# Layer with gated recurrence, biased attention, and a two-expert-per-token routed mixture

A Trainium2 kernel in raw Bass, and a series of changes to it. Each change is traced through the code, then its result is given.

The kernel runs five engine programs that are ordered only by semaphores. A mixer stage projects x with weights split into high and low halves, streams the weight units through the first three slots of a 12-slot ring, and runs a gated recurrence and a causal attention whose results meet in an output projection and a layer norm. A router then writes slot records, and the expert loop gathers rows of x1_dram, multiplies them by gate, up and down weights on PE, and scatters the results into pair_dram. If an expert has more than CAP = 128 rows, an overflow branch repeats this for 48 further turns with ring slots 0 to 5 and ov_rec. A closing loop over four row tiles adds the two weighted pair rows to the scaled x1, normalises, and stores the output.

## The inputs

The reference program's inputs, by name, type and shape:

~~~text
x: float32 [1, 512, 1024]
w_in: float32 [1, 1024, 3584]
t5_bias: float32 [32, 8]
hgrn_lb_logits: float32 [2, 512]
hgrn_norm_w: float32 [1, 512]
w_o: float32 [1, 1024, 1024]
ln1_g: float32 [1, 1024]
ln1_b: float32 [1, 1024]
w_group: float32 [1, 1024, 4]
b_group: float32 [1, 4]
w_expert: float32 [1, 4, 1024, 4]
b_expert: float32 [1, 4, 4]
w_gate: float32 [1, 16, 1024, 512]
w_up: float32 [1, 16, 1024, 512]
w_down: float32 [1, 16, 512, 1024]
ln2_g: float32 [1, 1024]
ln2_b: float32 [1, 1024]
~~~

## The kernel

This version passes the check below. Parts that the changes do not touch are left out, as marked.

~~~python
import math
from contextlib import ExitStack
import numpy as np
import concourse.bass as bass
from concourse import mybir
F32 = mybir.dt.float32
F32R = mybir.dt.float32r
I32 = mybir.dt.int32
U32 = mybir.dt.uint32
ALU = mybir.AluOpType
ACT = mybir.ActivationFunctionType
AX = mybir.AxisListType
P = 128
SEQ, D, WIDTH, HEADS, DH = 512, 1024, 512, 8, 64
T = SEQ // P
KD = D // P
PAIRS = HEADS // 2
CH = 64
NCH = SEQ // CH
N_BUCKETS, MAX_DISTANCE = 32, 128
NG, EPG, NE, DE = 4, 4, 16, 512
NL = NG + NE
LN_EPS, RMS_EPS = 1e-5, 1e-6
ALPHA = 2.0 ** 0.25
SCALE = DH ** -0.5
BIG = 1.0e30
STRIP = SEQ + P
F_FLOOR = 2.0 ** -63
CAP = 128
ROUNDS = SEQ // CAP - 1
PAD_PAIR = 4 * SEQ
UNIT = 2048
RING = 12
WBUF = 3
MIX_RING = 3
BLOCKS = [4, 3, 5, 6, 0, 1, 2]
WIN_UNITS = 2 * len(BLOCKS)
WO_UNITS = 4
MIX_UNITS = WIN_UNITS + WO_UNITS
LEVELS = [32, 16, 8, 4, 2, 1]
GROUPS = 4 * (1 + len(LEVELS))
C_ID, C_TRI, C_ONE = 0, P, 2 * P
C_MASK = 3 * P
C_SCAN = C_MASK + 64 * (1 + len(LEVELS))
C_W4 = C_SCAN + SEQ
C_E16 = C_W4 + 4
C_PAIR = C_E16 + NE
C_PAD = C_PAIR + 4 * T
NC = C_PAD + 2 * NE
# ... lines 50 to 76 left out
def build(nc, t, out, stage):
    with ExitStack() as ctx:
        def sb(name, shape, dt=F32):
            return ctx.enter_context(nc.sbuf_tensor(name, shape, dt))
        def sem(name):
            return ctx.enter_context(nc.semaphore(name))
        def sems(name, n):
            return [sem(f"{name}{i}") for i in range(n)]
        x1_dram = nc.dram_tensor("x1_dram", (SEQ, D), F32).ap()
        pair_dram = nc.dram_tensor("pair_dram", (2 * SEQ, D), F32).ap()
        slot_dram = nc.dram_tensor("slot_dram", (SEQ * NE, 2), I32).ap()
        strip_dram = nc.dram_tensor("strip_dram", (HEADS, STRIP), F32).ap()
# ... lines 89 to 107 left out
        def flat(slot):
            return ring[:, slot, :]
# ... lines 110 to 147 left out
        def o_off(i):
            return P * (i * (i + 1) // 2)
        def p_buf(h, i):
            return flat(10 + h % 2)[:, o_off(i):o_off(i) + P * (i + 1)]
        def pt_buf(h, i):
            if h % 2 == 0:
                return flat(4)[:, o_off(i):o_off(i) + P * (i + 1)]
            if i < 3:
                return flat(10)[:, 1280 + o_off(i):1280 + o_off(i) + P * (i + 1)]
            return flat(4)[:, 1280:1280 + P * (i + 1)]
        def f_pair(i):
            return flat(6 + i)
        lb2 = small[:, 0:8].rearrange("p (r a) -> p r a", r=2)
# ... lines 161 to 180 left out
        def rcol(*shape):
            n = int(np.prod(shape))
            v = rt[:, T * NE + r_at[0]:T * NE + r_at[0] + n]
            r_at[0] += n
            names = "abcd"[:len(shape)]
            return v.rearrange("p (%s) -> p %s" % (" ".join(names), " ".join(names)), **dict(zip(names, shape)))
# ... lines 187 to 191 left out
        psum = ctx.enter_context(nc.psum_tensor("psum", [P, 8, 512], F32))
        s_const, s_x, s_lb, s_small = sem("s_const"), sem("s_x"), sem("s_lb"), sem("s_small")
        s_raw = sems("s_raw", RING)
        s_hi, s_lo, s_used = sem("s_hi"), sem("s_lo"), sem("s_used")
        s_xt, s_xthi, s_xtlo = sem("s_xt"), sem("s_xthi"), sem("s_xtlo")
        s_evac = sem("s_evac")
        s_dve, s_act, s_pool = sem("s_dve"), sem("s_act"), sem("s_pool")
        s_lbready, s_lnf, s_kk, s_scan = sem("s_lbready"), sem("s_lnf"), sem("s_kk"), sem("s_scan")
        s_eb, s_d, s_ed, s_qe, s_ke = sem("s_eb"), sem("s_d"), sem("s_ed"), sem("s_qe"), sem("s_ke")
        s_w, s_zero = sem("s_w"), sem("s_zero")
        s_ket, s_ketok, s_kv, s_state = sem("s_ket"), sem("s_ketok"), sem("s_kv"), sem("s_state")
        s_prod, s_copied, s_abd, s_av = sem("s_prod"), sem("s_copied"), sem("s_abd"), sem("s_av")
        s_sq, s_ms, s_sqrt, s_r, s_gate = sem("s_sq"), sem("s_ms"), sem("s_sqrt"), sem("s_r"), sem("s_gate")
        s_tab, s_strip, s_stripsb, s_stripd, s_strips = sem("s_tab"), sem("s_strip"), sem("s_stripsb"), sem("s_stripd"), sem("s_strips")
        s_score, s_logit, s_prob, s_pt, s_ptsb, s_pv, s_mixa = sem("s_score"), sem("s_logit"), sem("s_prob"), sem("s_pt"), sem("s_ptsb"), sem("s_pv"), sem("s_mixa")
        s_mixt, s_mixthi, s_mixtlo = sem("s_mixt"), sem("s_mixthi"), sem("s_mixtlo")
        s_wo, s_xres, s_ln, s_lnw, s_var, s_std, s_x1 = sem("s_wo"), sem("s_xres"), sem("s_ln"), sem("s_lnw"), sem("s_var"), sem("s_std"), sem("s_x1")
        s_x1out, s_x1t, s_x1tsb, s_logits, s_wr = sem("s_x1out"), sem("s_x1t"), sem("s_x1tsb"), sem("s_logits"), sem("s_wr")
        s_abdfree, s_inter, s_mixr, s_flag = sem("s_abdfree"), sem("s_inter"), sem("s_mixr"), sem("s_flag")
        s_lin, s_rexp, s_mask, s_pos, s_addr = sem("s_lin"), sem("s_rexp"), sem("s_mask"), sem("s_pos"), sem("s_addr")
        s_pads, s_slotw, s_slots = sem("s_pads"), sem("s_slotw"), sem("s_slots")
        s_out, s_eps, s_x1n, s_rneed, s_memz, s_half = sem("s_out"), sem("s_eps"), sem("s_x1n"), sem("s_rneed"), sem("s_memz"), sem("s_half")
        s_gidx, s_sidx, s_st1, s_st2, s_bn, s_lg, s_res = sem("s_gidx"), sem("s_sidx"), sem("s_st1"), sem("s_st2"), sem("s_bn"), sem("s_lg"), sem("s_res")
        s_fw, s_facc, s_fl, s_fn, s_fm = sem("s_fw"), sem("s_facc"), sem("s_fl"), sem("s_fn"), sem("s_fm")
        s_xg = sems("s_xg", 2)
        s_et, s_ethi, s_etlo = sem("s_et"), sem("s_ethi"), sem("s_etlo")
        s_silu, s_h, s_ht, s_hthi, s_htlo = sem("s_silu"), sem("s_h"), sem("s_ht"), sem("s_hthi"), sem("s_htlo")
        s_y = sem("s_y")
        s_yout = sems("s_yout", 2)
        s_ov = {n: sem(f"s_ov_{n}") for n in ("turn", "free", "idx", "w", "xg", "xt", "xtsb", "gu", "silu", "h", "ht", "htsb", "y", "ysb", "yout")}
        s_pairs = sems("s_pairs", T)
        s_xo, s_fin, s_fv, s_fs, s_ft = sem("s_xo"), sem("s_fin"), sem("s_fv"), sem("s_fs"), sem("s_ft")
        w_in = t["w_in"].rearrange("(p k) (b n) -> p k b n", p=P, n=WIDTH)
        w_o = t["w_o"].rearrange("(k p) d -> p k d", p=P)
        wg = t["w_gate"].rearrange("e (p k) f -> e p (k f)", p=P)
        wu = t["w_up"].rearrange("e (p k) f -> e p (k f)", p=P)
        wd = t["w_down"].rearrange("e (p c) d -> e p (c d)", p=P)
        def bank(b, n=512):
            return psum[:, b, 0:n]
        def banks(b, n):
            return psum[:, b:b + n, :].rearrange("p b n -> p (b n)")
        def turned(ap):
            return ap.rearrange("p (n q) -> p n q", q=P)[:, :, ::-1]
        block = ctx.enter_context(nc.Block())
        @block.sync
        def _(sp):
            sp.dma_start(x_tok, t["x"].rearrange("(i p) d -> p i d", p=P)).then_inc(s_x, 16)
            sp.dma_start(cst[:, :], t["c_main"]).then_inc(s_const, 16)
            def mixer_unit(u):
                if u >= MIX_RING:
                    sp.wait_ge(s_lo, u - MIX_RING + 1)
                dst = ring[:, u % MIX_RING, :]
                if u < WIN_UNITS:
                    k = 4 * (u % 2)
                    sp.dma_start(dst.rearrange("p (k n) -> p k n", k=4), w_in[:, k:k + 4, BLOCKS[u // 2], :]).then_inc(s_raw[u % MIX_RING], 16)
                else:
                    k = 2 * (u - WIN_UNITS)
                    sp.dma_start(dst.rearrange("p (k n) -> p k n", k=2), w_o[:, k:k + 2, :]).then_inc(s_raw[u % MIX_RING], 16)
            for u in range(3):
                mixer_unit(u)
            with nc.allow_non_contiguous_dma(reason="a few small parameters"):
                sp.dma_start(lb2, t["hgrn_lb_logits"].rearrange("r (a p) -> p r a", p=P)).then_inc(s_lb, 16)
            sp.dma_start(tab[0:N_BUCKETS, :], t["t5_bias"]).then_inc(s_tab, 16)
            sp.dma_start(rbias[:, 0:NG], t["b_group"].broadcast_to((P, NG))).then_inc(s_small, 16)
            sp.dma_start(rbias[:, NG:NL], t["b_expert"].broadcast_to((P, NE))).then_inc(s_small, 16)
            sp.dma_start(hot, t["c_hot"]).then_inc(s_tab, 16)
            sp.dma_start(nw[:, :], t["hgrn_norm_w"].broadcast_to((P, WIDTH))).then_inc(s_small, 16)
            for u in range(3, 6):
# ... lines 260 to 265 left out
            sp.wait_ge(s_stripd, 16)
            for h in range(HEADS):
                skew = bass.AP(tensor=strip_dram.tensor, offset=h * STRIP, ap=[[1, P], [1, SEQ]])
                sp.dma_start(strips[:, h, :], skew).then_inc(s_strips, 16)
            for u in range(14, MIX_UNITS):
                mixer_unit(u)
            def expert_unit(m, e_g, e_d, slot):
                kind, half = m
                src, e = {"g": (wg, e_g), "u": (wu, e_g), "d": (wd, e_d)}[kind]
                sp.dma_start(ring[:, slot, :], src[bass.ds(e, 1), :, half * UNIT:(half + 1) * UNIT].rearrange("a p n -> (a p) n")).then_inc(s_raw[slot], 16)
# ... lines 276 to 309 left out
                    kind = step[(n - 4) % 6]
                    s = 1 + (n - 4) // 6
                    expert_unit(kind, s + 2 * j, s - 1 + 2 * j, (n + 3) % RING)
            for n in range(12 + 12 * (NE // 2 - 2), 6 * NE):
                s = 1 + (n - 4) // 6
                kind = step[(n - 4) % 6]
                if s == NE:
                    kind = [("d", 0), ("d", 1)][n - (4 + 6 * (NE - 1))]
                sp.wait_ge(s_lo, n + 7)
                expert_unit(kind, s, s - 1, (n + 3) % RING)
            sp.wait_ge(s_flag, 2)
            over = sp.value_load(over_i[0:1, 0:1], min_val=0, max_val=1)
            with sp.If(over > 0):
                for b in range(2):
                    sp.wait_ge(s_yout[b], 16 * (NE // 2))
                ov_slots = slot_dram.rearrange("(r p e) c -> r e p c", p=P, e=NE)
                with sp.Fori(0, ROUNDS) as r:
                    with sp.Fori(0, NE) as e:
                        sp.wait_ge(s_ov["free"], r * NE + e + 1)
                        sp.dma_start(ov_rec[:, :], ov_slots[bass.ds(r + 1, 1), bass.ds(e, 1), :, :].rearrange("a b p c -> (a b p) c")).then_inc(s_ov["idx"], 16)
                        for q in range(6):
                            sp.dma_start(ring[:, q, :], (wg, wu, wd)[q // 2][bass.ds(e, 1), :, (q % 2) * UNIT:(q % 2 + 1) * UNIT].rearrange("a p n -> (a p) n")).then_inc(s_ov["w"], 16)
                sp.wait_ge(s_ov["yout"], 16 * ROUNDS * NE)
            sp.wait_ge(s_lo, MIX_UNITS + 6 * NE)
            sp.dma_start(f_x1, x1_dram.rearrange("(i p) d -> p i d", p=P)).then_inc(s_xo, 16)
            sp.dma_start(f_g, t["ln2_g"].broadcast_to((P, D))).then_inc(s_fw, 16)
            sp.dma_start(f_b, t["ln2_b"].broadcast_to((P, D))).then_inc(s_fw, 16)
            for b in range(2):
                sp.wait_ge(s_yout[b], 16 * (NE // 2))
            for i in range(T):
                sp.dma_start(f_pair(i), pair_dram[i * 2 * P:(i + 1) * 2 * P, :].rearrange("(p k) d -> p (k d)", k=2)).then_inc(s_pairs[i], 16)
            for i in range(T):
                sp.wait_ge(s_fin, i + 1)
                sp.dma_start(out[i * P:(i + 1) * P, :], f_x1[:, i, :]).then_inc(s_out, 16)
            sp.wait_ge(s_out, 16 * T)
        @block.gpsimd
        def _(pool):
            pool.wait_ge(s_small, 16 * 3)
            pool.wait_ge(s_scan, PAIRS)
            b_ch = hb.rearrange("p a (c s) -> p (a c) s", s=CH)
            pool.tensor_tensor(wlev[1].rearrange("p a (c s) -> p (a c) s", s=CH), b_ch,
                               b_ch[:, :, CH - 1:CH].broadcast_to((P, PAIRS * NCH, CH)), ALU.subtract).then_inc(s_d, 1)
            for l, m in enumerate(LEVELS):
                if l == 0:
                    pass
                elif l == 1:
                    pool.wait_ge(s_ket, T)
                else:
                    pool.wait_ge(s_prod, 4 * (l - 1) + 4)
# ... lines 359 to 381 left out
            def gather(e):
                if e >= 2:
                    pool.wait_ge(s_et, e - 1)
                pool.indirect_dma_start(out=xg[:, e % 2, :], out_offset=None, in_=x1_dram,
                                        in_offset=bass.IndirectOffsetOnAxis(ap=slots[:, e, 0:1].bitcast(U32), axis=0)).then_inc(s_xg[e % 2], 16)
            gather(0)
            gather(1)
            for e in range(NE):
                if e + 2 < NE:
                    gather(e + 2)
                pool.wait_ge(s_y, e + 1)
                pool.indirect_dma_start(out=pair_dram, out_offset=bass.IndirectOffsetOnAxis(ap=slots[:, e, 1:2].bitcast(U32), axis=0),
                                        in_=yb[:, e % 2, :], in_offset=None, bounds_check=2 * SEQ - 1, oob_is_err=False).then_inc(s_yout[e % 2], 16)
            for b in range(2):
                pool.wait_ge(s_yout[b], 16 * (NE // 2))
            pool.wait_ge(s_flag, 2)
            over = pool.value_load(over_i[0:1, 0:1], min_val=0, max_val=1)
            with pool.If(over > 0):
                pool.sem_inc(s_ov["free"], 1)
                with pool.Fori(0, ROUNDS * NE) as i:
                    pool.wait_ge(s_ov["idx"], 16 * i + 16)
                    pool.sem_inc(s_ov["turn"], 1)
                    pool.indirect_dma_start(out=xg[:, 0, :], out_offset=None, in_=x1_dram,
                                            in_offset=bass.IndirectOffsetOnAxis(ap=ov_rec[:, 0:1].bitcast(U32), axis=0)).then_inc(s_ov["xg"], 16)
                    pool.wait_ge(s_ov["ysb"], i + 1)
                    pool.sem_inc(s_ov["turn"], 1)
                    pool.indirect_dma_start(out=pair_dram, out_offset=bass.IndirectOffsetOnAxis(ap=ov_rec[:, 1:2].bitcast(U32), axis=0),
                                            in_=yb[:, 0, :], in_offset=None, bounds_check=2 * SEQ - 1, oob_is_err=False).then_inc(s_ov["yout"], 16)
                    pool.wait_ge(s_ov["yout"], 16 * i + 16)
                    pool.sem_inc(s_ov["free"], 1)
            for i in range(T):
                pool.wait_ge(s_fm, i + 1)
                pool.tensor_tensor(f_x1[:, i, :], f_x1[:, i, :], f_b, ALU.add).then_inc(s_fin, 1)
        @block.tensor
        def _(pe):
            def three(dst, lh, ll, rh, rl, first, last, done=None):
                pe.matmul(dst, lh, rh, start=first, stop=False, skip_group_check=True)
                pe.matmul(dst, lh, rl, start=False, stop=False, skip_group_check=True)
                return pe.matmul(dst, ll, rh, start=False, stop=last, skip_group_check=True)
            pe.wait_ge(s_x, 16)
            pe.wait_ge(s_const, 16)
            for k in range(KD):
                for i in range(T):
                    last = pe.transpose(psum[:, k, i * P:(i + 1) * P], x_tok[:, i, k::KD], ident)
                last.then_inc(s_xt, 1)
            def project(n):
                base = 4 * (n % 2)
                by_channel = BLOCKS[n] in (0, 1, 3, 4)
                for u in (2 * n, 2 * n + 1):
                    pe.wait_ge(s_lo, u + 1)
                    w = u % WBUF
                    for kk in range(4):
                        k = 4 * (u % 2) + kk
                        if n == 0:
                            pe.wait_ge(s_xtlo, max(k + 1, 4))
                        for j in range(4):
                            ws = slice(kk * WIDTH + j * P, kk * WIDTH + (j + 1) * P)
                            wr_ = slice(kk * WIDTH, (kk + 1) * WIDTH)
                            ts = slice(j * P, (j + 1) * P)
                            first, last = k == 0, k == KD - 1
                            if by_channel:
                                ins = three(bank(base + j), w_hi[:, w, ws], w_lo[:, w, ws], act_hi[:, k, :], act_lo[:, k, :], first, last)
                            else:
                                ins = three(bank(base + j), act_hi[:, k, ts], act_lo[:, k, ts], w_hi[:, w, wr_], w_lo[:, w, wr_], first, last)
                    ins.then_inc(s_used, 1)
            for n in range(4):
                if n == 1:
                    pe.wait_ge(s_xtlo, KD)
                if n >= 2:
                    pe.wait_ge(s_evac, n - 1)
                if n == 1:
                    pe.wait_ge(s_tab, 32)
                    pe.wait_ge(s_flag, 1)
                    pe.matmul(psum[0:HEADS, 7, 0:512], tab, hot[:, 0:512], start=True, stop=True).then_inc(s_strip, 1)
                    pe.matmul(psum[0:HEADS, 6, 0:P], tab, hot[:, 512:STRIP], start=True, stop=True).then_inc(s_strip, 1)
                    pe.wait_ge(s_stripsb, 2)
                project(n)
            pe.wait_ge(s_ke, 1)
            pe.wait_ge(s_evac, 3)
            for i in range(T):
                if i >= 2:
                    pe.wait_ge(s_ketok, i - 1)
                for a in range(PAIRS):
                    last = pe.transpose(psum[:, 2 + i % 2, a * P:(a + 1) * P], wlev[1][:, a, i * P:(i + 1) * P], ident)
                last.then_inc(s_ket, 1)
            def products(g):
# ... lines 468 to 472 left out
                for hh2 in range(2):
                    a = 2 * pg + hh2
                    for c in range(NCH):
# ... lines 476 to 478 left out
                        else:
                            lhs = rhs = wlev[(lev - 1) % 2][rows, a, cs]
                        o = psum[64 * (c % 2):64 * (c % 2) + 64, g % 2, hh2 * 256 + (c // 2) * CH:hh2 * 256 + (c // 2 + 1) * CH]
                        last = pe.matmul(o, lhs, rhs, start=(hh2 == 0 and c < 2), stop=True, skip_group_check=True)
                last.then_inc(s_prod, 1)
            pe.wait_ge(s_evac, 4)
            pe.wait_ge(s_qe, 1)
            pe.wait_ge(s_zero, 1)
            for c in range(NCH):
                rows = slice(64 * (c % 2), 64 * (c % 2) + 64)
                if c < NCH - 1:
# ... lines 490 to 493 left out
                    for a in range(PAIRS):
                        last = pe.matmul(psum[:, 2 + c % 2, a * P:(a + 1) * P], ke_tok[rows, c // 2, a * P:(a + 1) * P],
                                         hv[rows, c // 2, a * P:(a + 1) * P], start=(a == 0), stop=True, skip_group_check=True)
                    last.then_inc(s_kv, 1)
                if c == 4:
# ... lines 499 to 502 left out
                for a in range(PAIRS):
                    last = pe.matmul(psum[rows, 4 + c // 2, a * P:(a + 1) * P], qe[:, a, c * CH:(c + 1) * CH],
                                     state[:, c % 2, a, :], start=(a == 0), stop=False, skip_group_check=True)
                last.then_inc(s_inter, 1)
            for g in range(8, GROUPS):
# ... lines 508 to 526 left out
            NU = HEADS * T
            def scores(n):
                h, i = n // T, n % T
                rows = slice(64 * (h % 2), 64 * (h % 2) + 64)
                if n >= 2:
                    pe.wait_ge(s_logit, n - 1)
                pe.matmul(psum[:, 4 + n % 2, 0:P * (i + 1)], aq[rows, h // 2, i * P:(i + 1) * P], ak[rows, h // 2, 0:P * (i + 1)],
                          start=True, stop=True).then_inc(s_score, 1)
            def probs_t(n):
                h, i = n // T, n % T
                pe.wait_ge(s_prob, n + 1)
                if n >= 2:
                    pe.wait_ge(s_ptsb, n - 1)
                for j in range(i + 1):
                    last = pe.transpose(psum[:, 6 + n % 2, j * P:(j + 1) * P], p_buf(h, i)[:, j * P:(j + 1) * P], ident)
                last.then_inc(s_pt, 1)
            def values(n):
                h, i = n // T, n % T
                pe.wait_ge(s_ptsb, n + 1)
                for j in range(i + 1):
                    last = pe.matmul(psum[:, i, h * DH:(h + 1) * DH], pt_buf(h, i)[:, j * P:(j + 1) * P], av[:, j, h * DH:(h + 1) * DH],
                                     start=(j == 0), stop=(j == i), skip_group_check=True)
                last.then_inc(s_pv, 1)
# ... lines 550 to 604 left out
            def transpose_x(e, b):
                pe.wait_ge(s_xg[b], 8 * (e - b) + 16)
                if not (isinstance(e, int) and e == 0):
                    pe.wait_ge(s_etlo, e)
                for k in range(KD):
                    last = pe.transpose(psum[:, k // 4, (k % 4) * P:(k % 4 + 1) * P], xg[:, b, k::KD], ident)
                last.then_inc(s_et, 1)
            def in_unit(dst, b, half, v0, j):
                pe.wait_ge(s_lo, MIX_UNITS + v0 + 1 + 12 * j)
                w = v0 % WBUF
                for kk in range(4):
                    k = 4 * half + kk
                    xs = slice(k * P, (k + 1) * P)
                    ws = slice(kk * DE, (kk + 1) * DE)
                    last = three(bank(dst), e_hi[:, b, xs], e_lo[:, b, xs], w_hi[:, w, ws], w_lo[:, w, ws], k == 0, k == KD - 1)
                last.then_inc(s_used, 1)
            def transpose_h(s):
                pe.wait_ge(s_h, s)
                for c in range(4):
                    last = pe.transpose(psum[:, 4, c * P:(c + 1) * P], hh[:, c::4], ident)
                last.then_inc(s_ht, 1)
            def down_unit(half, v0, j):
                pe.wait_ge(s_lo, MIX_UNITS + v0 + 1 + 12 * j)
                w = v0 % WBUF
                for cc in range(2):
                    c = 2 * half + cc
                    hs = slice(c * P, (c + 1) * P)
                    for dhalf in range(2):
                        ws = slice(cc * D + dhalf * 512, cc * D + dhalf * 512 + 512)
                        last = three(bank(5 + dhalf), h_hi[:, hs], h_lo[:, hs], w_hi[:, w, ws], w_lo[:, w, ws], c == 0, c == 3)
                last.then_inc(s_used, 1)
            def step(s0, j, following=True):
                s, b, v = s0 + 2 * j, s0 % 2, 4 + 6 * (s0 - 1)
                pe.wait_ge(s_etlo, s + 1)
# ... lines 639 to 668 left out
            down_unit(1, 6 * NE - 1, 0)
            pe.wait_ge(s_flag, 2)
            over = pe.value_load(over_i[0:1, 0:1], min_val=0, max_val=1)
            with pe.If(over > 0):
                pe.wait_ge(s_y, NE)
                with pe.Fori(0, ROUNDS * NE) as i:
                    pe.wait_ge(s_ov["xg"], 16 * i + 16)
                    for k in range(KD):
                        last = pe.transpose(psum[:, k // 4, (k % 4) * P:(k % 4 + 1) * P], xg[:, 0, k::KD], ident)
                    last.then_inc(s_ov["xt"], 1)
                    pe.wait_ge(s_ov["xtsb"], i + 1)
                    pe.wait_ge(s_ov["w"], 16 * 6 * i + 16 * 6)
                    for which in range(2):
                        for k in range(KD):
                            last = pe.matmul(bank(2 + which), flat(6)[:, k * P:(k + 1) * P],
                                             ring[:, 2 * which + k // 4, (k % 4) * DE:(k % 4 + 1) * DE], start=(k == 0), stop=(k == KD - 1))
                    last.then_inc(s_ov["gu"], 1)
                    pe.wait_ge(s_ov["h"], i + 1)
                    for c in range(4):
                        last = pe.transpose(psum[:, 4, c * P:(c + 1) * P], hh[:, c::4], ident)
                    last.then_inc(s_ov["ht"], 1)
                    pe.wait_ge(s_ov["htsb"], i + 1)
                    for dhalf in range(2):
                        for c in range(4):
# ... lines 693 to 697 left out
        def _(act):
            def hi(u):
                act.wait_ge(s_raw[u % MIX_RING], 16 * (u // MIX_RING) + 16)
                if u >= WBUF:
                    act.wait_ge(s_used, u - WBUF + 1)
                act.activation(w_hi[:, u % WBUF, :], ring[:, u % MIX_RING, :], ACT.Copy).then_inc(s_hi, 1)
# ... lines 704 to 711 left out
            for half in range(2):
                act.wait_ge(s_strip, half + 1)
                n = 512 if half == 0 else P
                act.activation(strip_sb[:, 512 * half:512 * half + n], psum[0:HEADS, 7 - half, 0:n], ACT.Copy, scale=-1.0).then_inc(s_stripsb, 1)
            act.wait_ge(s_used, 2)
            act.activation(flat(8), banks(0, 4), ACT.Sigmoid).then_inc(s_evac, 1)
# ... lines 718 to 736 left out
            def level(l):
                m = LEVELS[l]
                act.wait_ge(s_d, l + 2)
                v = flat([7, 6][l % 2]).rearrange("p (n s) -> p n s", s=2 * m)
                act.activation(v[:, :, 0:m], v[:, :, 0:m], ACT.Exp, scale=-1.0).then_inc(s_ed, 1)
                act.activation(v[:, :, m:2 * m], v[:, :, m:2 * m], ACT.Exp).then_inc(s_ed, 1)
# ... lines 743 to 786 left out
            NU = HEADS * T
            def probs(n):
                h, i = n // T, n % T
                act.wait_ge(s_logit, n + 1)
                act.activation(p_buf(h, i), p_buf(h, i), ACT.Exp, scale=-1.0, bias=nmax[:, n:n + 1], accum_out=psums[:, n:n + 1]).then_inc(s_prob, 1)
            def pt_copy(n):
                h, i = n // T, n % T
                act.wait_ge(s_pt, n + 1)
                if h >= 2:
                    act.wait_ge(s_pv, n - 2 * T + 1)
                act.activation(pt_buf(h, i), psum[:, 6 + n % 2, 0:P * (i + 1)], ACT.Copy).then_inc(s_ptsb, 1)
            for n in range(NU + 1):
                if n < NU:
# ... lines 800 to 807 left out
            hi(17)
            def ehi(v0, j):
                slot = (v0 + 3) % RING
                before = 1 + v0 // RING + (MIX_UNITS // MIX_RING if slot < MIX_RING else 0)
                act.wait_ge(s_raw[slot], 16 * before + 16 * j)
                act.wait_ge(s_used, MIX_UNITS + v0 - WBUF + 1 + 12 * j)
                act.activation(w_hi[:, v0 % WBUF, :], ring[:, slot, :], ACT.Copy).then_inc(s_hi, 1)
            ehi(0, 0)
            ehi(1, 0)
            act.wait_ge(s_eps, 2)
            for i in range(T):
                act.wait_ge(s_var, i + 1)
                act.activation(rstd[:, i:i + 1], mv[:, i, 1:2], ACT.Sqrt, bias=eps_ln).then_inc(s_std, 1)
                act.wait_ge(s_ln, i + 1)
                act.activation(x_res[:, i, :], x_res[:, i, :], ACT.Identity, scale=rstd[:, i:i + 1], bias=nmr[:, i:i + 1]).then_inc(s_x1n, 1)
                act.wait_ge(s_x1t, i + 1)
                if i >= 2:
                    act.wait_ge(s_logits, i - 1)
                act.activation(misc[:, (i % 2) * D:(i % 2) * D + D], banks(2 * i, 2), ACT.Copy).then_inc(s_x1tsb, 1)
            ehi(2, 0)
            act.wait_ge(s_rneed, 1)
            act.activation(r_ge, r_ge, ACT.Exp).then_inc(s_rexp, 1)
            act.wait_ge(s_rneed, 2)
            act.activation(r_ee, r_ee, ACT.Exp).then_inc(s_rexp, 1)
            def xt_hi(e, b):
                act.wait_ge(s_et, e + 1)
                act.activation(e_hi[:, b, :], banks(0, 2), ACT.Copy).then_inc(s_ethi, 1)
            def silu(e, v0, j):
                act.wait_ge(s_used, MIX_UNITS + v0 + 12 * j)
                act.activation(gs, bank(2), ACT.Silu).then_inc(s_silu, 1)
            def ht_hi(s):
                act.wait_ge(s_ht, s)
                act.activation(h_hi, bank(4), ACT.Copy).then_inc(s_hthi, 1)
            def y_out(e, b, v0, j):
                act.wait_ge(s_used, MIX_UNITS + v0 + 12 * j)
                if not (isinstance(e, int) and e < 2):
                    act.wait_ge(s_yout[b], 8 * (e - b))
                act.activation(yb[:, b, :], banks(5, 2), ACT.Copy).then_inc(s_y, 1)
            def step(s0, j, following=True, ahead=True):
                s, b, v = s0 + 2 * j, s0 % 2, 4 + 6 * (s0 - 1)
                ehi(v + 3, j)
                ht_hi(s)
                ehi(v + 4, j)
                silu(s, v + 2, j)
                ehi(v + 5, j)
                y_out(s - 1, 1 - b, v + 4, j)
                if following:
                    xt_hi(s + 1, 1 - b)
                ehi(v + 6, j)
                ehi(v + 7, j)
                if ahead:
                    ehi(v + 8, j)
            xt_hi(0, 0)
            ehi(3, 0)
            ehi(4, 0)
            silu(0, 2, 0)
            xt_hi(1, 1)
            ehi(5, 0)
            ehi(6, 0)
            step(1, 0)
            with act.Fori(0, NE // 2 - 2) as j:
# ... lines 869 to 873 left out
            y_out(NE - 1, 1, 6 * NE, 0)
            act.wait_ge(s_flag, 2)
            over = act.value_load(over_i[0:1, 0:1], min_val=0, max_val=1)
            with act.If(over > 0):
                act.wait_ge(s_yout[0], 16 * (NE // 2))
                with act.Fori(0, ROUNDS * NE) as i:
                    act.wait_ge(s_ov["xt"], i + 1)
                    act.activation(flat(6)[:, 0:D], banks(0, 2), ACT.Copy).then_inc(s_ov["xtsb"], 1)
                    act.wait_ge(s_ov["gu"], i + 1)
                    act.activation(gs, bank(2), ACT.Silu).then_inc(s_ov["silu"], 1)
                    act.wait_ge(s_ov["ht"], i + 1)
                    act.activation(flat(7)[:, 0:512], bank(4), ACT.Copy).then_inc(s_ov["htsb"], 1)
                    act.wait_ge(s_ov["y"], i + 1)
                    act.activation(yb[:, 0, :], banks(5, 2), ACT.Copy).then_inc(s_ov["ysb"], 1)
            act.wait_ge(s_xo, 16)
            act.activation(f_x1[:, :, :], f_x1[:, :, :], ACT.Copy, scale=ALPHA).then_inc(s_ft, 1)
# ... lines 890 to 895 left out
        def _(dve):
            links = [0]
            def link(ins):
                links[0] += 1
                ins.then_inc(s_dve, 1)
                dve.wait_ge(s_dve, links[0])
            def lo(u):
                dve.wait_ge(s_hi, u + 1)
                if u >= WBUF:
                    dve.wait_ge(s_used, u - WBUF + 1)
                dve.tensor_tensor(w_lo[:, u % WBUF, :], ring[:, u % MIX_RING, :], w_hi[:, u % WBUF, :].bitcast(F32), ALU.subtract).then_inc(s_lo, 1)
            dve.memset(tab[N_BUCKETS:N_BUCKETS + 1, :], -BIG).then_inc(s_flag, 1)
            dve.memset(eps_ln, LN_EPS).then_inc(s_eps, 1)
            dve.memset(eps_rms, RMS_EPS).then_inc(s_eps, 1)
# ... lines 910 to 914 left out
            for k in range(KD):
                dve.wait_ge(s_xthi, k + 1)
                dve.tensor_tensor(act_lo[:, k, :], bank(k), act_hi[:, k, :].bitcast(F32), ALU.subtract).then_inc(s_xtlo, 1)
            dve.wait_ge(s_lnf, 1)
            link(dve.tensor_tensor(lbs, lbe[:, 0, :], lbe[:, 1, :], ALU.add))
# ... lines 920 to 949 left out
            def level(l):
                m = LEVELS[l]
                dve.wait_ge(s_ed, 2 * l + 3)
                view = lambda f: f.rearrange("p (n s) -> p n s", s=2 * m)
                v, k, q = view(flat([7, 6][l % 2])), view(flat(4)), view(flat(3))
                dve.tensor_tensor(v[:, :, 0:m], v[:, :, 0:m], k[:, :, 0:m], ALU.mult).then_inc(s_half, 1)
                dve.tensor_tensor(v[:, :, m:2 * m], v[:, :, m:2 * m], q[:, :, m:2 * m], ALU.mult).then_inc(s_w, 1)
            def keep(g):
                lev = g // 4
                dve.wait_ge(s_prod, g + 1)
                if g == 0:
                    dve.wait_ge(s_memz, 1)
                if lev > 0:
                    dve.wait_ge(s_copied, g - 3)
                mask = cst[:, C_MASK + 64 * lev:C_MASK + 64 * lev + 64].bitcast(U32).rearrange("p (a t) -> p a t", a=1).broadcast_to((P, 8, 64))
                dve.copy_predicated(amat[:, g % 4, :].rearrange("p (n t) -> p n t", t=64), mask,
                                    bank(g % 2).rearrange("p (n t) -> p n t", t=64)).then_inc(s_copied, 1)
# ... lines 967 to 1015 left out
            NU = HEADS * T
            dve.wait_ge(s_strips, 16 * HEADS)
            dve.wait_ge(s_evac, 7)
            for n in range(NU):
# ... lines 1020 to 1040 left out
            def elo(v0, j):
                slot = (v0 + 3) % RING
                dve.wait_ge(s_hi, MIX_UNITS + v0 + 1 + 12 * j)
                dve.wait_ge(s_used, MIX_UNITS + v0 - WBUF + 1 + 12 * j)
                dve.tensor_tensor(w_lo[:, v0 % WBUF, :], ring[:, slot, :], w_hi[:, v0 % WBUF, :].bitcast(F32), ALU.subtract).then_inc(s_lo, 1)
# ... lines 1046 to 1049 left out
            def shift_scale(i):
                link(dve.reciprocal(rstd[:, i:i + 1], rstd[:, i:i + 1]))
                return dve.scalar_tensor_tensor(out=nmr[:, i:i + 1], in0=mv[:, i, 0:1], scalar=-1.0, in1=rstd[:, i:i + 1], op0=ALU.mult, op1=ALU.mult)
            def stats(x, i):
                for half in range(2):
                    dve.bn_stats(bst[:, i, half, :], x[:, 512 * half:512 * half + 512]).then_inc(s_bn, 1)
            def scaled(i):
                dve.wait_ge(s_x1n, i + 1)
                dve.tensor_tensor(x_res[:, i, :], x_res[:, i, :], lng, ALU.mult).then_inc(s_lg, 1)
                dve.wait_ge(s_lg, i + 1)
                dve.tensor_tensor(x_res[:, i, :], x_res[:, i, :], lnb, ALU.add).then_inc(s_x1, 1)
            def routed(i):
                dve.wait_ge(s_logits, i + 1)
                dve.tensor_tensor(r_l[:, i, :], psum[:, 2 * i, 0:NL], rbias, ALU.add).then_inc(s_lin, 1)
            dve.wait_ge(s_small, 48)
            for i in range(T):
# ... lines 1066 to 1086 left out
            def bc(ap, n):
                return ap.broadcast_to((P, T, n))
# ... lines 1089 to 1093 left out
            w4 = cst[:, C_W4:C_W4 + 4].rearrange("p (a n) -> p a n", a=1)
            def first_max(e, hot, top):
                link(dve.tensor_reduce(top, e, AX.X, ALU.max))
                link(dve.tensor_tensor(hot, e, bc(top, 4), ALU.is_equal))
                link(dve.tensor_tensor(hot, hot, bc(w4, 4), ALU.mult))
                link(dve.tensor_reduce(r_m, hot, AX.X, ALU.max))
                link(dve.tensor_tensor(hot, hot, bc(r_m, 4), ALU.is_equal))
# ... lines 1101 to 1103 left out
            for g in range(NG):
                dst = r_e if g == 0 else r_tmp
                link(dve.tensor_tensor(dst, r_l[:, :, NG + EPG * g:NG + EPG * g + EPG], bc(r_gh[:, :, g:g + 1], EPG), ALU.mult))
                if g:
                    link(dve.tensor_tensor(r_e, r_e, r_tmp, ALU.add))
            link(dve.tensor_reduce(r_m, r_e, AX.X, ALU.max))
            dve.tensor_tensor(r_e, r_e, bc(r_m, EPG), ALU.subtract).then_inc(s_rneed, 1)
            dve.wait_ge(s_rexp, 2)
# ... lines 1112 to 1123 left out
            dve.wait_ge(s_pos, 1)
            pos = psum[:, 7, 0:T * NE].rearrange("p (i e) -> p i e", i=T)
            e16 = cst[:, C_E16:C_E16 + NE].rearrange("p (a e) -> p a e", a=1)
            link(dve.tensor_scalar(r_pos, pos, float(NE), None, ALU.mult))
# ... lines 1128 to 1131 left out
            dve.tensor_copy(addr_i[:, :, :], r_adr).then_inc(s_addr, 1)
            link(dve.tensor_reduce(r_cnt, psum[:, 7, T * NE:(T + 1) * NE], AX.X, ALU.max))
            link(dve.tensor_scalar(r_cnt, r_cnt, float(CAP), None, ALU.is_gt))
            dve.tensor_copy(over_i[:, :], r_cnt).then_inc(s_flag, 1)
            def xt_lo(e, b):
                dve.wait_ge(s_ethi, e + 1)
                dve.tensor_tensor(e_lo[:, b, :], banks(0, 2), e_hi[:, b, :].bitcast(F32), ALU.subtract).then_inc(s_etlo, 1)
            def hidden(e, v0, j):
                dve.wait_ge(s_used, MIX_UNITS + v0 + 12 * j)
                dve.wait_ge(s_silu, e + 1)
                dve.tensor_tensor(hh, bank(3), gs, ALU.mult).then_inc(s_h, 1)
            def step(s0, j, following=True, ahead=True):
                s, b, v = s0 + 2 * j, s0 % 2, 4 + 6 * (s0 - 1)
                elo(v + 3, j)
# ... lines 1146 to 1162 left out
            elo(6, 0)
            step(1, 0)
            with dve.Fori(0, NE // 2 - 2) as j:
                step(2, j)
                step(3, j)
            step(NE - 2, 0)
            step(NE - 1, 0, following=False, ahead=False)
            dve.wait_ge(s_hthi, NE)
            dve.tensor_tensor(h_lo, bank(4), h_hi.bitcast(F32), ALU.subtract).then_inc(s_htlo, 1)
            dve.wait_ge(s_flag, 2)
            over = dve.value_load(over_i[0:1, 0:1], min_val=0, max_val=1)
            with dve.If(over > 0):
                with dve.Fori(0, ROUNDS * NE) as i:
                    dve.wait_ge(s_ov["silu"], i + 1)
                    dve.tensor_tensor(hh, bank(3), gs, ALU.mult).then_inc(s_ov["h"], 1)
            dve.wait_ge(s_ft, 1)
            dve.wait_ge(s_fw, 32)
            for i in range(T):
                dve.wait_ge(s_pairs[i], 16)
                y = f_x1[:, i, :]
                for k in range(2):
                    dve.scalar_tensor_tensor(out=y, in0=f_pair(i)[:, k * D:(k + 1) * D], scalar=wgt[:, i, k:k + 1], in1=y,
                                             op0=ALU.mult, op1=ALU.add).then_inc(s_facc, 1)
                    dve.wait_ge(s_facc, 2 * i + k + 1)
                stats(y, i)
                dve.wait_ge(s_bn, 2 * (T + i) + 2)
                dve.bn_aggr(mv[:, i, :], bst[:, i, :, :].rearrange("p b n -> p (b n)")).then_inc(s_fv, 1)
                dve.wait_ge(s_fs, i + 1)
                dve.wait_ge(s_fv, i + 1)
                shift_scale(i).then_inc(s_fl, 1)
                dve.wait_ge(s_fn, i + 1)
                dve.tensor_tensor(y, y, f_g, ALU.mult).then_inc(s_fm, 1)
SHAPES = {
    "x": (SEQ, D), "w_in": (D, 7 * WIDTH), "t5_bias": (N_BUCKETS, HEADS), "hgrn_lb_logits": (2, WIDTH), "hgrn_norm_w": (1, WIDTH),
    "w_o": (D, D), "ln1_g": (1, D), "ln1_b": (1, D), "w_group": (D, NG), "b_group": (1, NG), "w_expert": (NG, D, EPG),
    "b_expert": (1, NE), "w_gate": (NE, D, DE), "w_up": (NE, D, DE), "w_down": (NE, DE, D), "ln2_g": (1, D), "ln2_b": (1, D),
}
STAGE = ""
def kernel(**inputs):
# ... lines 1202 to 1204 left out
    arrays, t = {}, {}
    main, hot = shape_constants()
    laid = {n: np.ascontiguousarray(inputs[n]).reshape(s) for n, s in SHAPES.items()}
    laid["c_main"], laid["c_hot"] = main, hot
    for n, a in laid.items():
        arrays["in_" + n] = a
        t[n] = nc.dram_tensor("in_" + n, a.shape, mybir.dt.from_np(a.dtype), kind="ExternalInput").ap()
    out = nc.dram_tensor("out", (SEQ, D), F32, kind="ExternalOutput").ap()
# ... lines 1213 to 1215 left out
~~~

## The check

Each version is built for the chip and then run in the instruction-level simulator with its race detector on. The run must end, and the outputs must be finite and agree with the reference within bounds. A version can fail by a data race (a PSUM bank conflict among them), a semaphore race, a deadlock, NaN or inf, wrong values, a read of memory that it has not written, or a refusal by the build. The simulator fills memory that was never written with NaN and refuses most reads of bytes that still belong to an earlier tile.

## Change 1, to the kernel above

~~~diff
--- before.py
+++ after.py
@@ -218,7 +218,7 @@
         s_silu, s_h, s_ht, s_hthi, s_htlo = sem("s_silu"), sem("s_h"), sem("s_ht"), sem("s_hthi"), sem("s_htlo")
         s_y = sem("s_y")
         s_yout = sems("s_yout", 2)
-        s_ov = {n: sem(f"s_ov_{n}") for n in ("turn", "free", "idx", "w", "xg", "xt", "xtsb", "gu", "silu", "h", "ht", "htsb", "y", "ysb", "yout")}
+        s_ov = {n: sem(f"s_ov_{n}") for n in ("turn", "idx", "w", "xg", "xt", "xtsb", "gu", "silu", "h", "ht", "htsb", "y", "ysb", "yout")}
         s_pairs = sems("s_pairs", T)
         s_xo, s_fin, s_fv, s_fs, s_ft = sem("s_xo"), sem("s_fin"), sem("s_fv"), sem("s_fs"), sem("s_ft")
         w_in = t["w_in"].rearrange("(p k) (b n) -> p k b n", p=P, n=WIDTH)
@@ -325,7 +325,7 @@
                 ov_slots = slot_dram.rearrange("(r p e) c -> r e p c", p=P, e=NE)
                 with sp.Fori(0, ROUNDS) as r:
                     with sp.Fori(0, NE) as e:
-                        sp.wait_ge(s_ov["free"], r * NE + e + 1)
+                        sp.wait_ge(s_ov["yout"], 16 * (r * NE + e))
                         sp.dma_start(ov_rec[:, :], ov_slots[bass.ds(r + 1, 1), bass.ds(e, 1), :, :].rearrange("a b p c -> (a b p) c")).then_inc(s_ov["idx"], 16)
                         for q in range(6):
                             sp.dma_start(ring[:, q, :], (wg, wu, wd)[q // 2][bass.ds(e, 1), :, (q % 2) * UNIT:(q % 2 + 1) * UNIT].rearrange("a p n -> (a p) n")).then_inc(s_ov["w"], 16)
@@ -397,7 +397,6 @@
             pool.wait_ge(s_flag, 2)
             over = pool.value_load(over_i[0:1, 0:1], min_val=0, max_val=1)
             with pool.If(over > 0):
-                pool.sem_inc(s_ov["free"], 1)
                 with pool.Fori(0, ROUNDS * NE) as i:
                     pool.wait_ge(s_ov["idx"], 16 * i + 16)
                     pool.sem_inc(s_ov["turn"], 1)
@@ -408,7 +407,6 @@
                     pool.indirect_dma_start(out=pair_dram, out_offset=bass.IndirectOffsetOnAxis(ap=ov_rec[:, 1:2].bitcast(U32), axis=0),
                                             in_=yb[:, 0, :], in_offset=None, bounds_check=2 * SEQ - 1, oob_is_err=False).then_inc(s_ov["yout"], 16)
                     pool.wait_ge(s_ov["yout"], 16 * i + 16)
-                    pool.sem_inc(s_ov["free"], 1)
             for i in range(T):
                 pool.wait_ge(s_fm, i + 1)
                 pool.tensor_tensor(f_x1[:, i, :], f_x1[:, i, :], f_b, ALU.add).then_inc(s_fin, 1)
~~~

The change drops the semaphore s_ov["free"] and makes the sync engine wait on s_ov["yout"] at 16 * (r * NE + e) before each overflow load. Two things are to be checked: whether that count implies that every reader of ov_rec and ring slots 0 to 5 in the previous turn has finished, and whether the first turn's loads, whose wait is for zero, are ordered after the main expert loop's accesses.

In turn t = r * NE + e, the gather and the scatter on gpsimd both read ov_rec. PE starts on `pe.wait_ge(s_ov["xg"], 16 * i + 16)`, so the gather has landed. The gate and up matmuls read slots 0 to 3, and `act.wait_ge(s_ov["y"], i + 1)` holds the copy into yb until the down product, the user of slots 4 and 5. That copy raises ysb, and the scatter follows. gpsimd waits for yout at `16 * i + 16` inside each turn, so one scatter is in flight at a time. A count of 16 * t therefore lies behind every reader of turn t - 1.

For t = 0 the wait is for zero and orders nothing. Ahead of the loops stands `sp.wait_ge(s_yout[b], 16 * (NE // 2))`: eight scatters of 16 for each b. Expert 15's scatter follows `y_out(NE - 1, 1, 6 * NE, 0)`, which waits for s_used at 18 + 96 = 114. Every unit is multiplied by then, and each was preceded by its ehi and elo reads through s_lo. The main loop indexes with slots, not ov_rec, so the first loads are ordered as well.

Verdict: it passes the check.

Result: the version passed the check.

## Change 2, on top of change 1

~~~diff
--- before.py
+++ after.py
@@ -431,7 +431,7 @@
                     for kk in range(4):
                         k = 4 * (u % 2) + kk
                         if n == 0:
-                            pe.wait_ge(s_xtlo, max(k + 1, 4))
+                            pe.wait_ge(s_xtlo, k + 1)
                         for j in range(4):
                             ws = slice(kk * WIDTH + j * P, kk * WIDTH + (j + 1) * P)
                             wr_ = slice(kk * WIDTH, (kk + 1) * WIDTH)
~~~

The change lowers the tensor engine's wait in project(0) from s_xtlo at max(k + 1, 4) to s_xtlo at k + 1. Two things are to be checked: whether act_hi[:, k, :] and act_lo[:, k, :] are complete when s_xtlo reaches k + 1, and whether the transposed x in banks 0 to 3 has been fully read before the matmuls write those banks.

DVE fills act_lo[:, k, :] for k = 0 to 7 in order, each after `dve.wait_ge(s_xthi, k + 1)`, and adds one to s_xtlo per step. Its queue is strictly in order. When s_xtlo reaches k + 1, the high and low halves of chunk k are both complete, so the operands of the matmuls are sound.

The outputs are another matter. In project(0), base is 0 and BLOCKS[0] = 4 takes the `by_channel` arm, so already at k = 0 the j loop writes bank(0) to bank(3). These banks hold the transposed x of chunks 0 to 3. The wait at k = 0 is now s_xtlo at 1, which says only that bank 0 has been read out; s_lo at 1 counts a weight unit, and lo(0) waits for s_hi, not for x.

The j = 0 matmuls are safe. The first j = 1 matmul overwrites bank 1 on all 128 partitions, while the rounding of bank 1 into act_hi[:, 1, :], announced by s_xthi at 2, and the subtraction from bank(1) may still be running. PE writes a bank that another engine is reading, with no wait between them.

Verdict: it fails with a data race.

Result: the version failed with a data race.

~~~text
PsumBankConflict: PSUM bank conflict (core 0): PE WRITE(psum) and the earlier Activation READ(psum) both use PSUM bank 1, partitions 0-31, and nothing orders them: the earlier instruction is Activation instruction #3 and engine PE is only synchronized with Activation instructions through #2. Two engines may not access one 2048-byte PSUM bank within the same 32-partition quadrant at the same time, reads included and whether or not their bytes overlap (here partitions 0-127 on Activation and 0-127 on PE): the bank is one single-ported RAM per partition and the hardware does not arbitrate. On trn2 the NEFF runs to completion and NRT reports TRAINIUM_NC_ERROR_TYPE_PSUM_COLLISION (NRT_EXEC_COMPLETED_WITH_ERR, code 1004), a colliding read can return corrupted data and a colliding Activation or DVE write is mostly dropped; measured for every pairing of a PE write, an Activation read or write and a DVE read or write in one block, clean across quadrants and across banks. Order the two with a semaphore wait, or put them on different banks. (neuron-cc's scheduler fences such pairs, in a pass concourse does not run; Tile serializes the accesses to each PSUM bank.)
[cut]
~~~

## Change 3, on top of change 1

~~~diff
--- before.py
+++ after.py
@@ -827,6 +827,7 @@
             act.activation(r_ge, r_ge, ACT.Exp).then_inc(s_rexp, 1)
             act.wait_ge(s_rneed, 2)
             act.activation(r_ee, r_ee, ACT.Exp).then_inc(s_rexp, 1)
+            ehi(2, 0)
             def xt_hi(e, b):
                 act.wait_ge(s_et, e + 1)
                 act.activation(e_hi[:, b, :], banks(0, 2), ACT.Copy).then_inc(s_ethi, 1)
@@ -1176,7 +1177,7 @@
             dve.wait_ge(s_ft, 1)
             dve.wait_ge(s_fw, 32)
             for i in range(T):
-                dve.wait_ge(s_pairs[i], 16)
+                dve.wait_ge(s_pairs[i % 2], 16 * (i // 2) + 16)
                 y = f_x1[:, i, :]
                 for k in range(2):
                     dve.scalar_tensor_tensor(out=y, in0=f_pair(i)[:, k * D:(k + 1) * D], scalar=wgt[:, i, k:k + 1], in1=y,
~~~

The change adds a second ehi(2, 0) call after the router exponentials and makes the vector engine wait on s_pairs[i % 2] at 16 * (i // 2) + 16. Two things are to be checked: whether s_hi still counts one finished w_hi unit for each elo wait, and whether the pair loads raise s_pairs[0] and s_pairs[1] to the counts awaited.

MIX_UNITS is 18, so `elo` for unit 2 waits for s_hi at 18 + 2 + 1 = 21. The ehi(2, 0) in front of `act.wait_ge(s_rneed, 1)` is still there and supplies that count. The added call rounds the same unit again, reading ring slot (2 + 3) % 12 = 5, and takes s_hi to 22. That is the count elo(3, 0) waits for, so s_hi runs one unit ahead of the finished w_hi.

Slot 5 is where this is met first. elo(2, 0) needs only the first rounding and takes s_lo to 21. Unit 14 is loaded into the same slot, (14 + 3) % 12 = 5, and reloads are released as in `sp.wait_ge(s_lo, n + 7)`, here 21. The DMA may overwrite slot 5 while the second ehi(2, 0) is still reading it.

The pair loads run `then_inc(s_pairs[i], 16)`, so each of the four semaphores stops at 16. At i = 2 the vector engine asks for s_pairs[0] at 32 and would wait for ever. That is a second fault, but the closing loop comes after all the experts.

Verdict: it fails with a data race.

Result: the version failed with a data race.

~~~text
RaceCondition: Single-core race (core 0)
WRITE(ring) without proper synchronization with prior op READ(ring) which is Activation instruction #170, but this WRITE is only synchronized with Activation instructions through #169. The current op is SDMA packets on HWDGE queue of SP (qSPDynamicHW) engines 0,1,2,3,4,5,6,7,8,9,10,11,12,13,14,15 (#62 on engine 0).
Prior Instruction I-3659 : ACT Activation wait:S[s_used]>=18 out=[dt.float32r@w_hi_set+4096:[[6144, 128], [1, 2048]]] in=[dt.float32@ring_set+10240:[[24576, 128], [1, 2048]], 0, 1, 0] func=ActivationFunctionType.Copy  update:S[s_hi]++1
[cut]
~~~
